# A change to a kernel

A Trainium2 kernel in Tile. Each change is traced through the code before it is run; then its result is given, and at the end why.

## The inputs

From the reference program:

~~~python
D_MODEL = 2048
BATCH = 1
SEQ = 256
DEPTH = 2
DEC_BATCH = 8
DEC_SEQ = 16
PAST_LEN = 128
CHUNK = 64
Q_BLOCK = 64
HEAD_DIM = 128
ATT_WIDTH = D_MODEL // 2
CONV_WIDTH = D_MODEL // 4
POOL_WIDTH = D_MODEL // 4
N_HEADS = ATT_WIDTH // HEAD_DIM
N_KV_HEADS = 2
KV_WIDTH = N_KV_HEADS * HEAD_DIM
N_IDX_HEADS = 16
IDX_DIM = 64
TOPK_MAX = 256
ROPE_THETA = 10000.0
CONV_K = 31
POOL_WINDOWS = (2, 4, 8, 16)
N_POOL_GROUPS = 4
POOL_GROUP = POOL_WIDTH // N_POOL_GROUPS
POOL_HIST = 15
PLE_DIM = 256
EPS = 1e-6
_SPLITS = (("q", ATT_WIDTH), ("k", KV_WIDTH), ("v", KV_WIDTH), ("qi", N_IDX_HEADS * IDX_DIM),
           ("ki", IDX_DIM), ("wi", N_IDX_HEADS), ("g_att", ATT_WIDTH), ("glu", 2 * CONV_WIDTH),
           ("g_conv", CONV_WIDTH), ("pool_in", POOL_WIDTH), ("g_pool", POOL_WIDTH))
N_IN = 2 * ATT_WIDTH + 2 * KV_WIDTH + N_IDX_HEADS * IDX_DIM + IDX_DIM + N_IDX_HEADS + 3 * CONV_WIDTH + 2 * POOL_WIDTH
kernel_name = "hybrid_stream_dsa_conv_pool"
def setup_inputs(seed: int = 0) -> dict:
    key = jax.random.key(seed)
    ks = jax.random.split(key, 24)
    nrm = lambda k, shape, s: jax.random.normal(k, shape, jnp.float32) * s
    return {
        "x_prompt": nrm(ks[0], (BATCH, SEQ, D_MODEL), 1.0),
        "x_sample": nrm(ks[1], (DEC_BATCH, DEC_SEQ, D_MODEL), 1.0),
        "p_prompt": nrm(ks[2], (DEPTH, BATCH, SEQ, PLE_DIM), 1.0),
        "p_sample": nrm(ks[3], (DEPTH, DEC_BATCH, DEC_SEQ, PLE_DIM), 1.0),
        "cache_k": nrm(ks[4], (DEPTH, DEC_BATCH, PAST_LEN, N_KV_HEADS, HEAD_DIM), 1.0),
        "cache_v": nrm(ks[5], (DEPTH, DEC_BATCH, PAST_LEN, N_KV_HEADS, HEAD_DIM), 1.0),
        "cache_kidx": nrm(ks[6], (DEPTH, DEC_BATCH, PAST_LEN, IDX_DIM), 1.0),
        "state_conv": nrm(ks[7], (DEPTH, DEC_BATCH, CONV_K - 1, CONV_WIDTH), 0.5),
        "state_pool": nrm(ks[8], (DEPTH, DEC_BATCH, POOL_HIST, POOL_WIDTH), 1.0),
        "norm_mix": 1.0 + nrm(ks[9], (DEPTH, D_MODEL), 0.05),
        "w_in": nrm(ks[10], (DEPTH, D_MODEL, N_IN), D_MODEL ** -0.5),
        "conv_w": nrm(ks[11], (DEPTH, CONV_K, CONV_WIDTH), CONV_K ** -0.5),
        "conv_b": nrm(ks[12], (DEPTH, CONV_WIDTH), 0.02),
        "conv_ln_g": 1.0 + nrm(ks[13], (DEPTH, CONV_WIDTH), 0.05),
        "conv_ln_b": nrm(ks[14], (DEPTH, CONV_WIDTH), 0.02),
        "conv_pw": nrm(ks[15], (DEPTH, CONV_WIDTH, CONV_WIDTH), CONV_WIDTH ** -0.5),
        "pool_w": nrm(ks[16], (DEPTH, N_POOL_GROUPS, POOL_GROUP, POOL_GROUP), POOL_GROUP ** -0.5),
        "pool_scale": 1.0 + nrm(ks[17], (DEPTH, POOL_WIDTH), 0.1),
        "w_out": nrm(ks[18], (DEPTH, D_MODEL, D_MODEL), D_MODEL ** -0.5),
        "norm_ple": 1.0 + nrm(ks[19], (DEPTH, D_MODEL), 0.05),
        "w_ple_gate": nrm(ks[20], (DEPTH, D_MODEL, D_MODEL), D_MODEL ** -0.5),
        "w_ple_proj": nrm(ks[21], (DEPTH, PLE_DIM, D_MODEL), PLE_DIM ** -0.5),
        "norm_final": 1.0 + nrm(ks[22], (D_MODEL,), 0.05),
    }
def setup_inputs(seed=0):
    import zlib
    import numpy as np
    out = dict(_drawn_inputs(seed))
    spreads = {}
    factors = {'conv_b': 4.811, 'conv_ln_g': 3.655, 'conv_ln_b': 8.0, 'norm_ple': 3.759}
    for name, (base, spread) in spreads.items():
        noise = np.random.default_rng([zlib.crc32(name.encode()), seed]).standard_normal(out[name].shape)
        drawn = base * np.exp(spread * noise) if base else spread * noise
        out[name] = __import__('jax').numpy.asarray(drawn.astype(out[name].dtype))
    for name, factor in factors.items():
        out[name] = (out[name] * factor).astype(out[name].dtype)
    return out
~~~

## The kernel

This version passes the check below. Parts that the changes do not touch are left out, as marked.

~~~python
from collections import deque
from contextlib import ExitStack
import concourse.bass as bass
import concourse.tile as tile
from concourse import mybir
from concourse._compat import with_exitstack
F32 = mybir.dt.float32
F32R = mybir.dt.float32r
BF16 = mybir.dt.bfloat16
AF = mybir.ActivationFunctionType
OP = mybir.AluOpType
AX = mybir.AxisListType.X
DEPTH = 2
D = 2048
KD = 16
TP = 256
NB = 8
TS = 16
N = TP + NB * TS
PAST = 128
KS = PAST + TS
EPS = 1e-6
CK = 31
WINDOWS = (2, 4, 8, 16)
HIST = 15
NEG = -3.0e38
# ... lines 27 to 40 stand in the diff
    nc = tc.nc
    V, A, G, T, S = nc.vector, nc.scalar, nc.gpsimd, nc.tensor, nc.sync
    const = ctx.enter_context(tc.tile_pool(name="const", bufs=1))
    wpool = ctx.enter_context(tc.tile_pool(name="w", bufs=1))
    act = ctx.enter_context(tc.tile_pool(name="act", bufs=1))
    psum = ctx.enter_context(tc.tile_pool(name="ps", bufs=1, space=bass.MemoryType.PSUM))
    dram = ctx.enter_context(tc.tile_pool(name="dr", bufs=1, space=bass.MemoryType.DRAM))
    pieces = []
    def add_piece(src, n):
        pieces.append((src, n))
    for i in range(4):
        add_piece(I["wpp"][0, i], 8)
    for l in range(DEPTH):
        at = 0
        for n, (kind, _) in enumerate(ORDER):
            if n == POOL_AT:
                add_piece(I["poolw"][l], 4)
            if n == CONV_AT:
                add_piece(I["convpw"][l, 0], 8)
                add_piece(I["convpw"][l, 1], 8)
            for _ in range(4 if kind == "v" else 2):
                add_piece(I["win"][l, at], 8)
                at += 1
        for i in range(32):
            add_piece(I["wout"][l, i], 8)
        for m in range(KD):
            if l > 0 and m % 4 == 0:
                add_piece(I["wpp"][l, m // 4], 8)
            add_piece(I["wple"][l, 2 * m], 8)
            add_piece(I["wple"][l, 2 * m + 1], 8)
    W = {}
# ... lines 72 to 78 stand in the diff
            src, n = pieces[i]
            r = wpool.tile([128, 8 * 128], F32, name="wraw", tag="wraw", bufs=RAWS)
            S.dma_start(out=r[:, :n * 128], in_=src)
            raw[i] = r
            st["dma"] += 1
    def w_split(upto):
        while st["split"] < min(upto, len(pieces)):
            i = st["split"]
            w_dma(i + 1)
            n = pieces[i][1] * 128
            r = raw.pop(i)
# ... lines 90 to 96 stand in the diff
        i = st["use"]
        st["use"] += 1
        w_split(i + 1)
        return W.pop(i)
    def w_ahead():
# ... lines 102 to 116 stand in the diff
        return vecs[:, l * 184 + off: l * 184 + off + n]
    NM, NP, CB, LG, LB, PS, CW, NF = 0, 16, 32, 36, 40, 44, 48, 172
    def tmp(shape=(128, N), name="t", bufs=6, dt=F32):
        return act.tile(list(shape), dt, name=name, tag="tmp" if name == "t" else name, bufs=bufs)
    def bank(tag):
        return psum.tile([128, 512], F32, name=tag, tag=tag, bufs=4)
    def stats(sumsq, n, out):
        ps = bank("sd")
        for i in range(3):
            T.matmul(ps[:, i:i + 1], sumsq.t[:, 128 * i:128 * i + 128], ones[:, 0:1], start=True, stop=True)
# ... lines 127 to 138 left out
        ps = bank("sd")
        for i in range(3):
            T.transpose(ps[:, 128 * i:128 * i + 128], y[:, i:i + 1].to_broadcast([128, 128]), ident)
        rb = act.tile([128, N], F32, name="rb", tag="rb", bufs=2)
        V.tensor_copy(rb, ps[:, :N])
        out["col"] = y
        out["rb"] = rb
    def split_scaled(x, g, hi, lo):
        A.activation(hi, x, AF.Copy, scale=g)
        V.scalar_tensor_tensor(lo, x, g, hi.bitcast(F32), OP.mult, OP.subtract)
    def split(x, hi, lo):
        A.activation(hi, x, AF.Copy)
        V.tensor_tensor(lo, x, hi.bitcast(F32), OP.subtract)
    class SumSq:
# ... lines 153 to 159 stand in the diff
            else:
# ... lines 161 to 167 stand in the diff
        def __init__(self, gen):
            self.g = gen
            self.done = False
        def step(self):
# ... lines 172 to 191 left out
        T.matmul(ps, hi_w, hx, start=first, stop=False)
        T.matmul(ps, hi_w, lx, start=False, stop=False)
        T.matmul(ps, lo_w, hx, start=False, stop=last)
    def mstep(xs, evac, gate):
        ps = bank("mm")
        for h in range(2):
            w_ahead()
            hi, lo = w_next()
            for j in range(8):
                k = 8 * h + j
                mm3(ps[:, :N], hi[:, 128 * j:128 * j + 128], lo[:, 128 * j:128 * j + 128], xs[k][0], xs[k][1],
                    k == 0, k == KD - 1)
# ... lines 204 to 206 left out
        pending.append(lambda: evac(ps))
    def ple_proj(i, phi, plo, put):
        w_ahead()
        hi, lo = w_next()
        for j in range(4):
            ps = bank("sd")
            for k in range(2):
                c = slice(256 * j + 128 * k, 256 * j + 128 * k + 128)
# ... lines 215 to 221 stand in the diff
        S.dma_start(out=t, in_=I["pT"][0, :, k])
        praw.append(t)
# ... lines 224 to 230 stand in the diff
        split(praw[k], phi[k], plo[k])
    xs, xt = [], []
    ss = SumSq()
    def x_in(k):
        x = buf("B", "hl"[k // 8], k % 8, f"x{k}", F32)
        S.dma_start(out=x, in_=I["xT"][k])
        xt.append(x)
    def x_split(k):
        hi = buf("A", "h", k, f"xh0_{k}")
        lo = buf("A", "l", k, f"xl0_{k}")
        split_scaled(xt[k], vec(0, NM + k), hi, lo)
        xs.append((hi, lo))
    x_dram = dram.tile([KD, 128, N], F32, name="x_dram")
    pp_dram = dram.tile([KD, 128, N], F32, name="pp_dram")
    def pp_out(m, ps):
        t = tmp()
        if m % 2:
            A.activation(t, ps[:, :N], AF.Copy)
        else:
            V.tensor_copy(t, ps[:, :N])
        S.dma_start(out=pp_dram[m], in_=t)
    for i in range(4):
        ple_proj(i, phi, plo, pp_out)
        for k in range(4 * i, 4 * i + 4):
# ... lines 255 to 270 stand in the diff
    for l in range(DEPTH):
        last = l == DEPTH - 1
        cur, oth = ("A", "B") if l % 2 == 0 else ("B", "A")
        flags = set()
        R = {}
        with ExitStack() as mixctx:
            mix = mixctx.enter_context(tc.tile_pool(name=f"mix{l}", bufs=1))
            def mt(shape, tag, bufs=1, dt=F32, name=None):
                return mix.tile(list(shape), dt, name=name or tag, tag=tag, bufs=bufs)
            tabs = {}
            def load_tab(i):
                tabs[i] = mt([128, 2, N], "tab", name=f"tab{i}")
# ... lines 283 to 289 stand in the diff
                S.dma_start(out=t, in_=I["selh"])
                A.activation(selh, t, AF.Copy)
            kiAB = mt([128, 2, N], "kipt", name="kiAB")
            G.memset(kiAB, 0.0)
            kT = [mt([128, N], f"kT{g}") for g in range(2)]
            Vt = mt([128, 3, 256], "Vt")
            qi = [buf(oth, "h", 8 + t, f"qi{l}_{t}", F32) for t in range(8)]
            qis = mt([128, NB, 8, TS], "qis", name="qis")
            qas = mt([128, NB, 8, TS], "qas")
            q = [buf(oth, "l", 8 + h, f"q{l}_{h}", F32) for h in range(8)]
            cacc = [None] * 4
            po = [None] * 4
            cat = {}
# ... lines 303 to 316 stand in the diff
            wi_s = mt([128, 2, NB], "wi_s")
            def ev_t0(ps):
                scale_tab(0)
                cosI, sinI = tabs[0][:, 0], tabs[0][:, 1]
                V.scalar_tensor_tensor(wiT, ps[96:112, :N], 1.0 / 32, R["rb"][96:112], OP.mult, OP.mult)
# ... lines 322 to 329 stand in the diff
                S.dma_start(out=O["kidx"][l, 0:32], in_=kiAB[0:32, 0, :])
                S.dma_start(out=O["kidx"][l, 32:64], in_=kiAB[64:96, 0, :])
                flags.add("t0")
            def ev_qi(t):
                def f(ps):
                    rope(ps, tabs[0][:, 0], tabs[0][:, 1], qi[t], qis[:, :, t, :])
                    if t == 7:
                        flags.add("qi")
                        load_tab(1)
                        scale_tab(1)
                return f
            def ev_k(g):
                def f(ps):
                    rope(ps, tabs[1][:, 0], tabs[1][:, 1], kT[g])
                    S.dma_start(out=O["k"][l, g], in_=kT[g])
                return f
            def ev_q(h):
                def f(ps):
                    rope(ps, tabs[1][:, 0], tabs[1][:, 1], q[h], qas[:, :, h, :])
                    flags.add(f"q{h}")
                return f
            u_t = {}
            def ev_gb(m):
                def f(ps):
                    t = tmp()
                    V.tensor_tensor(t, ps[:, :N], R["rb"], OP.mult)
                    th = mt([128, N], "gth", name="gth")
                    A.activation(th, t, AF.Tanh, scale=0.5)
                    R["gth"] = th
                return f
# ... lines 360 to 368 stand in the diff
                    t = tmp()
# ... lines 370 to 381 stand in the diff
                for m in range(4):
                    while f"ga{m}" not in flags:
                        yield
# ... lines 385 to 416 stand in the diff
                yield
                ln = {}
                yield from stats(ss, 512, ln)
# ... lines 420 to 423 left out
                for m in range(4):
                    d = tmp()
                    V.tensor_tensor(d, cacc[m], ln["rb"], OP.mult)
                    y = mt([128, N], "lnt", bufs=3)
                    A.activation(y, d, AF.Identity, bias=vec(l, LB + m), scale=vec(l, LG + m))
                    th = tmp()
                    A.activation(th, y, AF.Tanh, scale=0.5)
                    sv = mt([128, N], "lnt", bufs=3)
                    V.scalar_tensor_tensor(sv, th, 1.0, y, OP.add, OP.mult)
                    hi = buf(oth, "h", 4 + m, f"yh{l}_{m}")
                    lo = buf(oth, "h", 8 + m, f"yl{l}_{m}")
                    split(sv, hi, lo)
                    ys.append((hi, lo))
                    yield
                R["ys"] = ys
                flags.add("convy")
# ... lines 440 to 452 stand in the diff
                    V.tensor_tensor(u[:, HIST:HIST + TP], ps[:, :TP], R["rb"][:, :TP], OP.mult)
                    V.tensor_tensor(us[:, :, HIST:], ps[:, TP:N].rearrange("p (b j) -> p b j", b=NB), rbs, OP.mult)
                    S.dma_start(out=O["poolp"][l, g], in_=u[:, TP:TP + HIST])
                    S.dma_start(out=O["pools"][l, g], in_=u[:, HIST + TP:])
                    src = u
# ... lines 458 to 468 stand in the diff
                    ssv = src[:, HIST + TP:].rearrange("p (b j) -> p b j", b=NB)
                    V.tensor_tensor(r[:, :w - 1], src[:, HIST:HIST + w - 1], invc[:, :w - 1], OP.mult)
                    V.tensor_tensor(r[:, :w - 1], r[:, :w - 1], u[:, HIST:HIST + w - 1], OP.subtract)
                    V.scalar_tensor_tensor(r[:, w - 1:TP], src[:, HIST + w - 1:HIST + TP], 1.0 / w,
                                           u[:, HIST + w - 1:HIST + TP], OP.mult, OP.subtract)
                    V.scalar_tensor_tensor(r[:, TP:].rearrange("p (b j) -> p b j", b=NB), ssv[:, :, HIST:], 1.0 / w,
                                           us[:, :, HIST:], OP.mult, OP.subtract)
                    hi = buf(oth, "h", g, f"rh{l}_{g}")
                    lo = buf(oth, "l", g, f"rl{l}_{g}")
                    split(r, hi, lo)
                    r_t[g] = (hi, lo)
                return f
            def gate_out(ps, k, src, mul, half=False):
                g = tmp()
                V.scalar_tensor_tensor(g, ps[:, :N], 0.5, R["rb"], OP.mult, OP.mult)
                th = tmp()
# ... lines 485 to 488 left out
                V.scalar_tensor_tensor(c, src, mul, sg, OP.mult, OP.mult)
                hi = buf(oth, "h", k, f"ch{l}_{k}")
                A.activation(hi, c, AF.Copy)
                lo = buf(oth, "l", k, f"cl{l}_{k}")
                V.tensor_tensor(lo, c, hi.bitcast(F32), OP.subtract)
                cat[k] = (hi, lo)
            def ev_gp(g):
                return lambda ps: gate_out(ps, g, po[g], vec(l, PS + g))
            def ev_gc(m):
                return lambda ps: gate_out(ps, 4 + m, R["oc"][m], 0.5)
            def ev_gt(h):
# ... lines 500 to 506 stand in the diff
            masks = mt([128, KS], "masks", dt=BF16)
            def topk(work, n):
                v8 = mt([128, 8], "v8", bufs=2)
                for i in range(0, n, 8):
                    V.max(v8, work)
                    if n - i < 8:
                        V.memset(v8[:, n - i:], TAKEN)
                    V.match_replace(out=work, in_to_replace=v8, in_values=work, imm_value=TAKEN)
                    if i + 8 < n:
# ... lines 516 to 521 stand in the diff
                ps = bank("sd")
# ... lines 523 to 534 stand in the diff
                    yield
                for qt in range(2):
                    nk = 128 * (qt + 1)
                    acc = mt([128, TP], "sc", bufs=2)[:, :nk]
                    for t in range(8):
                        ps = bank("sd")
                        T.matmul(ps[:, :2 * nk].rearrange("p (a k) -> p a k", a=2),
                                 qi[t][:, 128 * qt:128 * qt + 128], kiAB[:, :, :nk], start=True, stop=True)
                        rl = mt([128, 512], "rp", bufs=2, name="rl")
                        A.activation(rl[:, :2 * nk], ps[:, :2 * nk], AF.Relu)
                        for j in range(2):
                            w = wi_tok[:, qt, 2 * t + j:2 * t + j + 1]
                            if t == 0 and j == 0:
                                V.tensor_scalar(acc, rl[:, :nk], w, None, OP.mult)
                            else:
                                V.scalar_tensor_tensor(acc, rl[:, j * nk:j * nk + nk], w, acc, OP.mult, OP.add)
                        yield
                    V.memset(acc[0:64, nk - 64:nk], NEG)
                    yield from topk(acc, 64)
                    V.tensor_scalar(maskp[qt], acc, TAKEN, OFF, OP.not_equal, OP.mult)
                    yield
                scp = bank("sd")
# ... lines 557 to 563 stand in the diff
                             stop=(b == NB - 1))
                kb = load_ki(0)
                yield
                before = None
                for b in range(NB):
                    nxt = load_ki(b + 1) if b + 1 < NB else None
                    ps = bank("sd")
                    T.matmul(ps[:, :2 * KS].rearrange("p (a k) -> p a k", a=2), qis[:, b].rearrange("p t j -> p (t j)"), kb,
                             start=True, stop=True)
                    if before is not None:
                        add_s(b - 1, before)
                    rl = mt([128, 512], "rp", bufs=2, name="rls")
# ... lines 576 to 582 stand in the diff
                flags.add("idx")
                sc = mt([128, TP], "sc", bufs=2)[:, :KS]
                V.tensor_copy(sc, scp[:, :KS])
                yield from topk(sc, KS // 4)
                V.tensor_scalar(masks, sc, TAKEN, OFF, OP.not_equal, OP.mult)
                def soft_p(qt, hp):
                    nk = 128 * (qt + 1)
                    g = hp // 2
                    ps = bank("sd")
                    for i in range(2):
# ... lines 593 to 600 stand in the diff
                    for i in range(2):
                        A.activation(p[:, i * nk:i * nk + nk], ps[:, i * nk:i * nk + nk], AF.Exp,
                                     bias=mx[:, i:i + 1], scale=SCALE, accum_out=sm[:, i:i + 1])
                    V.reciprocal(sm, sm)
                    for i in range(2):
                        V.tensor_scalar(p[:, i * nk:i * nk + nk], p[:, i * nk:i * nk + nk], sm[:, i:i + 1], None, OP.mult)
# ... lines 607 to 622 left out
                for g in range(2):
                    while f"q{4 * g + 3}" not in flags:
                        yield
                    for qt in range(2):
                        pt = mt([128, 2, 4, 128], "kipt", name="pt")
# ... lines 628 to 634 left out
                    yield
                def load_s(b):
                    c0 = TP + TS * b
# ... lines 638 to 644 stand in the diff
                    S.dma_start(out=vb, in_=I["cv"][l, b])
                    vn = vbn[0:TS, b % 2, 256:512]
                    S.dma_start(out=vn, in_=Vt[TS * b:TS * b + TS, 2, :])
                    return vb, vn
                def soft_s(b, kb):
                    ps = bank("sd")
                    T.matmul(ps[:, :KS], selh[:, b, :], masks, start=True, stop=False, skip_group_check=True)
# ... lines 652 to 659 stand in the diff
                    A.activation(p, ps[:, :KS], AF.Exp, bias=mx, scale=SCALE, accum_out=sm)
                    V.reciprocal(sm, sm)
                    V.tensor_scalar(p, p, sm, None, OP.mult)
                    return p
                def trans_s(p):
                    ps = bank("sd")
                    T.transpose(ps[:, 0:128], p[:, 0:128], ident)
                    T.transpose(ps[0:TS, 128:256], p[:, 128:KS], ident)
                    t = tmp()
                    pa, pn = t[:, 0:128], t[0:TS, 128:256]
                    A.activation(pa, ps[:, 0:128], AF.Copy)
                    A.activation(pn, ps[0:TS, 128:256], AF.Copy)
# ... lines 672 to 693 left out
            def v_step(gate):
                outs = [bank("mm")[:, 0:256] for _ in range(3)]
                for pc in range(4):
                    w_ahead()
                    hi, lo = w_next()
# ... lines 699 to 717 left out
            def pool_mm():
                hi, lo = w_next()
# ... lines 720 to 725 left out
            def conv_mm():
# ... lines 727 to 732 left out
                for m in range(4):
                    ps = bank("sd")
                    for k in range(4):
                        hi, lo = (a, b)[m // 2]
# ... lines 737 to 745 left out
            gate = lambda: "rb" in R
            evs = {"t0": lambda i: ev_t0, "qi": ev_qi, "k": ev_k, "q": ev_q, "gb": ev_gb, "ga": ev_ga, "pi": ev_pi,
                   "gp": ev_gp, "gc": ev_gc, "gt": ev_gt}
            stat_track = stats(ss, D, R)
            for n, (kind, i) in enumerate(ORDER):
                if n == POOL_AT:
                    pool_mm()
                if n == CONV_AT:
                    conv_mm()
                if kind == "v":
                    v_step(gate)
# ... lines 757 to 764 stand in the diff
            run_pending(gate)
        with ExitStack() as xctx:
            xp = xctx.enter_context(tc.tile_pool(name=f"x{l}", bufs=1))
            x = []
            for k in range(KD):
                t = xp.tile([128, N], F32, name=f"xr{l}_{k}", tag=f"xr{k}")
                S.dma_start(out=t, in_=I["xT"][k] if l == 0 else x_dram[k])
                x.append(t)
# ... lines 773 to 780 left out
            ss = SumSq()
            ys = [None] * KD
            def ev_out(m):
                def f(ps):
                    V.tensor_tensor(x[m], x[m], ps[:, :N], OP.add)
                    hi = buf(cur, "h", m, f"ph{l}_{m}")
                    lo = buf(cur, "l", m, f"pl{l}_{m}")
                    split_scaled(x[m], vec(l, NP + m), hi, lo)
                    ys[m] = (hi, lo)
                    ss.add(x[m])
# ... lines 791 to 797 left out
            ss2 = SumSq()
            xs2 = [None] * KD
            pps = {}
            def pp_keep(m, ps):
                pps[m] = xp.tile([128, N], F32, name="ppt", tag="ppt", bufs=6)
                A.activation(pps[m], ps[:, :N], AF.Copy)
            def ev_ple(m):
                def f(ps):
                    t = tmp()
                    V.tensor_tensor(t, ps[:, :N], R2["rb"], OP.mult)
                    th = tmp()
                    A.activation(th, t, AF.Tanh, scale=0.5)
# ... lines 810 to 816 stand in the diff
                        S.dma_start(out=x_dram[m], in_=x[m])
                        hi = buf(oth, "h", m, f"nh{l}_{m}")
                        lo = buf(oth, "l", m, f"nl{l}_{m}")
                        split_scaled(x[m], vec(l + 1, NM + m), hi, lo)
                        xs2[m] = (hi, lo)
                return f
            for m in range(KD):
                if l == 0:
                    pps[m] = xp.tile([128, N], F32, name="ppt", tag="ppt", bufs=6)
                    S.dma_start(out=pps[m], in_=pp_dram[m])
# ... lines 827 to 833 left out
            ss = ss2
            if last:
                RF = {}
                for _ in stats(ss, D, RF):
                    pass
                for k in range(KD):
                    eng = G if k % 3 == 2 else V
                    eng.tensor_tensor(x[k], x[k], RF["rb"], OP.mult)
                    S.dma_start(out=O["y"][k], in_=x[k])
# ... lines 843 to 858 stand in the diff
    pos = np.concatenate([np.arange(TP), PAST + np.tile(np.arange(TS), NB)]).astype(f)
    def table(half):
        e = (-np.arange(half, dtype=f) / f(half)).astype(f)
# ... lines 862 to 871 stand in the diff
    for n, w in (("q", 1024), ("k", 256), ("v", 256), ("qi", 1024), ("ki", 64), ("wi", 16), ("g_att", 1024),
                 ("glu", 1024), ("g_conv", 512), ("pool_in", 512), ("g_pool", 512)):
        off[n] = o
        o += w
    a = np.arange(128)
    half = np.concatenate([np.arange(32), 64 + np.arange(32), 32 + np.arange(32), 96 + np.arange(32)])
    start = {"q": off["q"], "k": off["k"], "gt": off["g_att"], "ga": off["glu"], "gb": off["glu"] + 512,
             "gc": off["g_conv"], "pi": off["pool_in"], "gp": off["g_pool"]}
    cols = []
    for kind, i in ORDER:
        if kind == "t0":
            cols.append(np.concatenate([off["ki"] + np.arange(32), off["ki"] + np.arange(32), off["ki"] + 32 + np.arange(32),
# ... lines 884 to 891 left out
def kernel(**inputs):
# ... lines 893 to 907 left out
    for (kind, i), cols in zip(ORDER, _columns()):
# ... lines 909 to 917 left out
    pw = g["conv_pw"].reshape(DEPTH, 4, 128, 4, 128).transpose(0, 2, 3, 1, 4)
    a["convpw"] = c(pw.reshape(DEPTH, 128, 2, 1024).transpose(0, 2, 1, 3))
    a["poolw"] = c(g["pool_w"].transpose(0, 2, 1, 3).reshape(DEPTH, 128, 512))
    ck = g["cache_kidx"].transpose(0, 1, 3, 2)
    z = np.zeros((DEPTH, NB, 32, PAST), f)
    k1, k2 = ck[:, :, :32], ck[:, :, 32:]
    a["ckiT"] = c(np.stack([np.concatenate([k1, z, k2, z], axis=2), np.concatenate([z, k1, z, k2], axis=2)], axis=3))
    a["ckT"] = c(g["cache_k"].transpose(0, 1, 4, 3, 2))
    a["cv"] = c(g["cache_v"].reshape(DEPTH, NB, PAST, 256))
    sc = np.zeros((DEPTH, 4, 128, NB, CK - 1 + TS), f)
    sc[..., :CK - 1] = g["state_conv"].reshape(DEPTH, NB, CK - 1, 4, 128).transpose(0, 3, 4, 1, 2)
    a["cstate"] = sc.reshape(DEPTH, 4, 128, -1)
# ... lines 930 to 936 stand in the diff
    for l in range(DEPTH):
# ... lines 938 to 944 stand in the diff
    outs = {"y": (KD, 128, N), "k": (DEPTH, 2, 128, N), "v": (DEPTH, 3, 128, 256), "kidx": (DEPTH, 64, N),
            "convp": (DEPTH, 4, 128, CK - 1), "convs": (DEPTH, 4, 128, NB * (CK - 1 + TS)),
            "poolp": (DEPTH, 4, 128, HIST), "pools": (DEPTH, 4, 128, NB * (HIST + TS))}
    nc = bacc.Bacc("TRN2", target_bir_lowering=False, num_devices=1)
    arrays = {f"in_{n}_dram": v for n, v in a.items()}
    I = {n: nc.dram_tensor(f"in_{n}_dram", v.shape, mybir.dt.from_np(v.dtype), kind="ExternalInput").ap()
         for n, v in a.items()}
    O = {n: nc.dram_tensor(f"out_{n}_dram", s, F32, kind="ExternalOutput").ap() for n, s in outs.items()}
    with tile.TileContext(nc, schedule_with_timeline_sim=True) as tc:
        hybrid_kernel(tc, I, O)
    r = run_bass_kernel_spmd(nc, [arrays], core_ids=[0]).results[0]
    o = {n: np.asarray(r[f"out_{n}_dram"]) for n in outs}
# ... lines 957 to 963 left out
    ps = o["pools"].reshape(DEPTH, 512, NB, HIST + TS)[..., TS:].transpose(0, 2, 3, 1)
# ... lines 965 to 972 left out
~~~

## The check

Each version is built for the chip and then run in the instruction-level simulator with its race detector on. The run must end, and the outputs must be finite and agree with the reference within bounds. A version can fail by a data race, a semaphore race, a deadlock, NaN or inf, wrong values, a read of memory that it has not written, or a refusal by the build. The simulator fills memory that was never written with NaN and refuses most reads of bytes that still belong to an earlier tile. Tile gives a tile its slot at its first write; tiles of one tag take their slots in the order in which the code first writes them, while other ready work may be reordered; a deadlock over slots is found when the kernel is built.

## Change 1, to the kernel above

~~~diff
--- before.py
+++ after.py
@@ -27,14 +27,13 @@
 TAKEN = -3.3e38
 OFF = -1.0e30
 SCALE = 128 ** -0.5
-UW = (CK - 1) + TP + NB * (CK - 1 + TS)
+HALO = CK - 1
 PW = HIST + TP + NB * (HIST + TS)
-ORDER = ([("t0", 0)] + [("qi", t) for t in range(8)] + [("pi", g) for g in (3, 2, 1, 0)]
-         + [("gb", 0), ("ga", 0), ("v", 0), ("gb", 1), ("ga", 1), ("k", 0), ("k", 1), ("q", 0), ("q", 1),
-            ("gb", 2), ("ga", 2), ("q", 2), ("q", 3), ("gb", 3), ("ga", 3), ("q", 4), ("q", 5), ("q", 6), ("q", 7)]
+ORDER = ([("t0", 0), ("gb", 0), ("ga", 0)] + [("qi", t) for t in range(8)] + [("gb", 1), ("ga", 1), ("v", 0)]
+         + [("pi", g) for g in (3, 2, 1, 0)] + [("k", 0), ("k", 1), ("gb", 2), ("ga", 2)] + [("q", h) for h in range(4)]
+         + [("gb", 3), ("ga", 3)] + [("q", h) for h in range(4, 8)]
          + [("gp", g) for g in range(4)] + [("gc", g) for g in range(4)] + [("gt", h) for h in range(8)])
-ON_POOL = {5, 7}
-POOL_AT = ORDER.index(("gb", 1))
+POOL_AT = ORDER.index(("gb", 3))
 CONV_AT = ORDER.index(("gc", 0))
 @with_exitstack
 def hybrid_kernel(ctx, tc, I, O):
@@ -72,7 +71,6 @@
     raw = {}
     st = {"dma": 0, "split": 0, "use": 0}
     RAWS, PARTS = 3, 4
-    on_pool = ON_POOL
     def w_dma(upto):
         while st["dma"] < min(upto, len(pieces)):
             i = st["dma"]
@@ -90,7 +88,7 @@
             hi = wpool.tile([128, 8 * 128], F32R, name="whi", tag="whi", bufs=PARTS)
             lo = wpool.tile([128, 8 * 128], F32R, name="wlo", tag="wlo", bufs=PARTS)
             A.activation(hi[:, :n], r[:, :n], AF.Copy)
-            (G if i in on_pool else V).tensor_tensor(lo[:, :n], r[:, :n], hi[:, :n].bitcast(F32), OP.subtract)
+            V.tensor_tensor(lo[:, :n], r[:, :n], hi[:, :n].bitcast(F32), OP.subtract)
             W[i] = (hi, lo)
             st["split"] += 1
     def w_next():
@@ -102,15 +100,12 @@
         i = st["use"]
         w_split(i + PARTS - 1)
         w_dma(i + PARTS - 1 + RAWS)
-    cst = const.tile([128, 1152], F32, name="cst")
+    cst = const.tile([128, 752], F32, name="cst")
     ident = cst[:, 0:128]
     selw = cst[:, 128:368]
-    emat = cst[:, 368:624]
-    dmask = cst[:, 624:752]
-    invc = cst[:, 752:768]
-    vecs = cst[:, 768:768 + 2 * 184]
+    invc = cst[:, 368:384]
+    vecs = cst[:, 384:384 + 2 * 184]
     ones = const.tile([128, 128], F32, name="ones")
-    onesm = const.tile([128, 128], F32, name="onesm")
     identb = const.tile([128, 128], BF16, name="identb")
     selh = const.tile([128, NB, 128], BF16, name="selh")
     def vec(l, off, n=1):
@@ -153,7 +148,7 @@
         def __init__(self):
             self.n = 0
             self.t = None
-        def add(self, x, eng=None, q=None):
+        def add(self, x, q=None):
             if self.t is None:
                 self.t = act.tile([128, N], F32, name="ss", tag="ss", bufs=2)
                 A.activation(self.t, x, AF.Square)
@@ -161,7 +156,7 @@
                 if q is None:
                     q = tmp()
                 A.activation(q, x, AF.Square)
-                (eng or G).tensor_tensor(self.t, self.t, q, OP.add)
+                V.tensor_tensor(self.t, self.t, q, OP.add)
     def buf(which, part, k, name, dt=F32R):
         return act.tile([128, N], dt, name=name, tag=f"{which}{part}{k}", bufs=1)
     class Track:
@@ -215,7 +210,6 @@
                 mm3(ps[:, :N], hi[:, c], lo[:, c], phi[k], plo[k], k == 0, k == 1)
             put(4 * i + j, ps)
     V.memset(ones, 1.0)
-    G.memset(onesm, 1.0 / 512)
     phi, plo, praw = [], [], []
     for k in range(2):
         t = buf("B", "h", 10 + k, f"praw{k}", F32)
@@ -224,7 +218,7 @@
         if k == 0:
             w_dma(1)
     w_dma(2)
-    S.dma_start(out=cst[:, 768:], in_=I["cst"][:, 768:])
+    S.dma_start(out=cst[:, 384:], in_=I["cst"][:, 384:])
     for k in range(2):
         phi.append(buf("B", "h", 8 + k, f"phi0_{k}"))
         plo.append(buf("B", "l", 8 + k, f"plo0_{k}"))
@@ -255,16 +249,12 @@
             x_in(k)
         for k in range(4 * i, 4 * i + 4):
             x_split(k)
-    S.dma_start(out=cst[:, :768], in_=I["cst"][:, :768])
+    S.dma_start(out=cst[:, :384], in_=I["cst"][:, :384])
     V.tensor_copy(identb, ident)
     def square_gen():
         for k in range(KD):
             q = buf("B", "l", 10 + k % 6, f"sq{k}", F32)
-            if k % 3 == 1:
-                G.tensor_tensor(q, xt[k], xt[k], OP.mult)
-                G.tensor_tensor(ss.t, ss.t, q, OP.add)
-            else:
-                ss.add(xt[k], V if k % 3 == 2 else G, q)
+            ss.add(xt[k], q)
             if k == 7:
                 yield
     tracks.append(Track(square_gen()))
@@ -283,7 +273,7 @@
                 S.dma_start(out=tabs[i], in_=I["tab"][i])
             def scale_tab(i):
                 for j in range(2):
-                    G.tensor_tensor(tabs[i][:, j], tabs[i][:, j], R["rb"], OP.mult)
+                    V.tensor_tensor(tabs[i][:, j], tabs[i][:, j], R["rb"], OP.mult)
             load_tab(0)
             if l == 0:
                 t = mt([128, NB, 128], "qas", name="selhf")
@@ -303,14 +293,15 @@
             def rope(ps, c, s, out, outs=None):
                 a = tmp()
                 b = tmp()
-                V.tensor_tensor(b[0:64], ps[64:128, :N], s[64:128], OP.mult)
-                V.tensor_tensor(b[64:128], ps[0:64, :N], s[0:64], OP.mult)
+                A.activation(b[0:64], ps[64:128, :N], AF.Copy)
+                A.activation(b[64:128], ps[0:64, :N], AF.Copy)
                 V.tensor_tensor(a, ps[:, :N], c, OP.mult)
+                V.tensor_tensor(b, b, s, OP.mult)
                 if outs is None:
-                    G.tensor_tensor(out, a, b, OP.add)
+                    V.tensor_tensor(out, a, b, OP.add)
                 else:
-                    G.tensor_tensor(out[:, :TP], a[:, :TP], b[:, :TP], OP.add)
-                    G.tensor_tensor(outs, a[:, TP:].rearrange("p (b j) -> p b j", b=NB),
+                    V.tensor_tensor(out[:, :TP], a[:, :TP], b[:, :TP], OP.add)
+                    V.tensor_tensor(outs, a[:, TP:].rearrange("p (b j) -> p b j", b=NB),
                                     b[:, TP:].rearrange("p (b j) -> p b j", b=NB), OP.add)
             wiT = mt([16, N], "gth", name="wiT")
             wi_tok = mt([128, 2, 16], "wi_tok")
@@ -322,8 +313,10 @@
                 a = tmp()
                 b = tmp()
                 V.tensor_tensor(a[0:96], ps[0:96, :N], cosI[0:96], OP.mult)
-                V.tensor_tensor(b[0:32], ps[64:96, :N], sinI[64:96], OP.mult)
-                V.tensor_tensor(b[64:96], ps[0:32, :N], sinI[0:32], OP.mult)
+                A.activation(b[0:32], ps[64:96, :N], AF.Copy)
+                A.activation(b[64:96], ps[0:32, :N], AF.Copy)
+                for r in (0, 64):
+                    V.tensor_tensor(b[r:r + 32], b[r:r + 32], sinI[r:r + 32], OP.mult)
                 for r in (0, 64):
                     V.tensor_tensor(kiAB[r:r + 32, 0, :], a[r:r + 32], b[r:r + 32], OP.add)
                     V.tensor_copy(kiAB[r + 32:r + 64, 1, :], kiAB[r:r + 32, 0, :])
@@ -360,9 +353,10 @@
             def pre_ga(m):
                 if m >= 2:
                     drain(lambda: f"conv{m - 2}" in flags)
-                u = mt([128, UW], "up", bufs=2, name="u")
-                G.memset(u[:, 0:30], 0.0)
-                S.dma_start(out=u[:, 30 + TP:], in_=I["cstate"][l, m])
+                u = mt([128, 24, HALO + TS], "up", bufs=2, name="u")
+                G.memset(u[:, 0, 0:30], 0.0)
+                G.memset(u[:, 1, 0:14], 0.0)
+                S.dma_start(out=u[:, 16:].rearrange("p b j -> p (b j)"), in_=I["cstate"][l, m])
                 u_t[m] = u
             def ev_ga(m):
                 def f(ps):
@@ -370,12 +364,12 @@
                     V.scalar_tensor_tensor(t, ps[:, :N], 0.5, R["rb"], OP.mult, OP.mult)
                     th = R["gth"]
                     u = u_t[m]
-                    us = u[:, 30 + TP:].rearrange("p (b j) -> p b j", b=NB)
-                    V.scalar_tensor_tensor(u[:, 30:30 + TP], th[:, :TP], 1.0, t[:, :TP], OP.add, OP.mult)
-                    V.scalar_tensor_tensor(us[:, :, 30:46], th[:, TP:].rearrange("p (b j) -> p b j", b=NB), 1.0,
-                                           t[:, TP:].rearrange("p (b j) -> p b j", b=NB), OP.add, OP.mult)
-                    S.dma_start(out=O["convp"][l, m], in_=u[:, TP:TP + 30])
-                    S.dma_start(out=O["convs"][l, m], in_=u[:, 30 + TP:])
+                    V.scalar_tensor_tensor(u[:, :, 30:46], th.rearrange("p (b j) -> p b j", b=24), 1.0,
+                                           t.rearrange("p (b j) -> p b j", b=24), OP.add, OP.mult)
+                    A.activation(u[:, 1:16, 14:30], u[:, 0:15, 30:46], AF.Copy)
+                    A.activation(u[:, 2:16, 0:14], u[:, 0:14, 32:46], AF.Copy)
+                    S.dma_start(out=O["convp"][l, m], in_=u[:, 15, 16:46])
+                    S.dma_start(out=O["convs"][l, m], in_=u[:, 16:].rearrange("p b j -> p (b j)"))
                     flags.add(f"ga{m}")
                 return f
             def conv_gen():
@@ -385,32 +379,26 @@
                     acc = buf(oth, "l", 4 + m, f"ca{l}_{m}", F32)
                     cacc[m] = acc
                     u = u_t[m]
-                    us = u[:, 30 + TP:].rearrange("p (b j) -> p b j", b=NB)
-                    as_ = acc[:, TP:].rearrange("p (b j) -> p b j", b=NB)
+                    av = acc.rearrange("p (b j) -> p b j", b=24)
                     for j in range(CK):
                         w = vec(l, CW + m * CK + j)
                         if j == 0:
-                            cb = vec(l, CB + m)
-                            V.tensor_scalar(acc[:, :TP], u[:, 0:TP], w, cb, OP.mult, OP.add)
-                            A.activation(as_, us[:, :, 0:16], AF.Identity, bias=cb, scale=w)
+                            V.tensor_scalar(av, u[:, :, 0:16], w, vec(l, CB + m), OP.mult, OP.add)
                         else:
-                            V.scalar_tensor_tensor(acc[:, :TP], u[:, j:j + TP], w, acc[:, :TP], OP.mult, OP.add)
-                            ct = mt([128, NB, TS], "ct", bufs=2)
-                            A.activation(ct, us[:, :, j:j + 16], AF.Copy, scale=w)
-                            G.tensor_tensor(as_, as_, ct, OP.add)
+                            V.scalar_tensor_tensor(av, u[:, :, j:j + 16], w, av, OP.mult, OP.add)
                         if j % 4 == 3:
                             yield
                     flags.add(f"conv{m}")
                 s = mt([128, N], "lnt", bufs=3)
                 s2 = mt([128, N], "lnt", bufs=3)
-                G.tensor_tensor(s, cacc[0], cacc[1], OP.add)
+                V.tensor_tensor(s, cacc[0], cacc[1], OP.add)
                 V.tensor_tensor(s2, cacc[2], cacc[3], OP.add)
-                G.tensor_tensor(s, s, s2, OP.add)
+                V.tensor_tensor(s, s, s2, OP.add)
                 yield
                 ps = bank("sd")
-                T.matmul(ps[:, :N], onesm, s, start=True, stop=True)
+                T.matmul(ps[:, :N], ones, s, start=True, stop=True)
                 for m in range(4):
-                    V.tensor_tensor(cacc[m], cacc[m], ps[:, :N], OP.subtract)
+                    V.scalar_tensor_tensor(cacc[m], ps[:, :N], -1.0 / 512, cacc[m], OP.mult, OP.add)
                 ss = SumSq()
                 for m in range(4):
                     ss.add(cacc[m])
@@ -440,13 +428,14 @@
             r_t = {}
             p_t = {}
             def pre_pi(g):
-                u = mt([128, PW], "up", bufs=2, name="pu")
+                u = mt([128, PW], "lnt", bufs=3, name="pu")
                 G.memset(u[:, 0:HIST], 0.0)
                 S.dma_start(out=u[:, HIST + TP:], in_=I["pstate"][l, g])
                 p_t[g] = u
             def ev_pi(g):
                 def f(ps):
                     w = WINDOWS[g]
+                    pre_pi(g)
                     u = p_t[g]
                     us = u[:, HIST + TP:].rearrange("p (b j) -> p b j", b=NB)
                     rbs = R["rb"][:, TP:].rearrange("p (b j) -> p b j", b=NB)
@@ -458,11 +447,8 @@
                     d = 1
                     while d < w:
                         dst = mt([128, PW], "lnt", bufs=3, name="pps")
-                        ssv = src[:, HIST + TP:].rearrange("p (b j) -> p b j", b=NB)
-                        dsv = dst[:, HIST + TP:].rearrange("p (b j) -> p b j", b=NB)
                         lo = 2 * d - 1
-                        G.tensor_tensor(dst[:, lo:HIST + TP], src[:, lo:HIST + TP], src[:, lo - d:HIST + TP - d], OP.add)
-                        G.tensor_tensor(dsv[:, :, lo:], ssv[:, :, lo:], ssv[:, :, lo - d:HIST + TS - d], OP.add)
+                        V.tensor_tensor(dst[:, lo:], src[:, lo:], src[:, lo - d:PW - d], OP.add)
                         src = dst
                         d *= 2
                     r = tmp()
@@ -500,7 +486,7 @@
                 def f(ps):
                     if h == 0:
                         drain(lambda: "att" in flags)
-                    G.tensor_copy(q[h][:, TP:].rearrange("p (b j) -> p b j", b=NB), qas[:, :, h, :])
+                    A.activation(q[h][:, TP:].rearrange("p (b j) -> p b j", b=NB), qas[:, :, h, :], AF.Copy)
                     gate_out(ps, 8 + h, q[h], 1.0)
                 return f
             maskp = [mt([128, 128 * (i + 1)], f"maskp{i}", dt=BF16) for i in range(2)]
@@ -516,6 +502,8 @@
                         v8 = mt([128, 8], "v8", bufs=2)
                         if i % 16 == 8:
                             yield
+            em = mt([128, 384], "rp", bufs=2, name="em")
+            S.dma_start(out=em, in_=I["em"])
             def att_gen():
                 while "t0" not in flags:
                     yield
@@ -523,12 +511,12 @@
                 for i in range(2):
                     T.transpose(ps[:, 16 * i:16 * i + 16], wiT[:, 128 * i:128 * i + 128], ident[0:16, 0:16])
                 for j in range(2):
-                    T.matmul(ps[:, 128 + 128 * j:256 + 128 * j], emat[0:16, 128 * j:128 * j + 128], wiT[:, TP:],
+                    T.matmul(ps[:, 128 + 128 * j:256 + 128 * j], em[0:16, 128 * j:128 * j + 128], wiT[:, TP:],
                              start=True, stop=True)
                 V.tensor_copy(wi_tok.rearrange("p a b -> p (a b)"), ps[:, 0:32])
                 w2 = mt([128, 2, 128], "rp", bufs=2, name="w2")
                 V.tensor_tensor(w2, ps[:, 128:384].rearrange("p (j c) -> p j c", j=2),
-                                dmask[:, None, :].to_broadcast([128, 2, 128]), OP.mult)
+                                em[:, None, 256:384].to_broadcast([128, 2, 128]), OP.mult)
                 V.tensor_reduce(wi_s.rearrange("p a b -> p (a b)"),
                                 w2.rearrange("p j (b c) -> p (j b) c", b=NB), axis=AX, op=OP.add)
                 while "qi" not in flags:
@@ -557,7 +545,7 @@
                 def load_ki(b):
                     kb = mt([128, 2, KS], "kb", bufs=2, name="kib")
                     S.dma_start(out=kb[:, :, :PAST], in_=I["ckiT"][l, b])
-                    G.tensor_copy(kb[:, :, PAST:], kiAB[:, :, TP + TS * b:TP + TS * b + TS])
+                    A.activation(kb[:, :, PAST:], kiAB[:, :, TP + TS * b:TP + TS * b + TS], AF.Copy)
                     return kb
                 def add_s(b, rl):
                     T.matmul(scp[:, :KS], selw[:, 112 - TS * b:240 - TS * b], rl[:, :KS], start=(b == 0),
@@ -576,7 +564,7 @@
                     for j in range(2):
                         V.tensor_scalar(rl[:, j * KS:j * KS + KS], ps[:, j * KS:j * KS + KS], 0.0,
                                         wi_s[:, j, b:b + 1], OP.max, OP.mult)
-                    G.tensor_tensor(rl[:, :KS], rl[:, :KS], rl[:, KS:2 * KS], OP.add)
+                    V.tensor_tensor(rl[:, :KS], rl[:, :KS], rl[:, KS:2 * KS], OP.add)
                     before, kb = rl, nxt
                     yield
                 add_s(NB - 1, before)
@@ -593,8 +581,8 @@
                         o = ps[:, i * nk:i * nk + nk]
                         T.matmul(o, q[2 * hp + i][:, 128 * qt:128 * qt + 128], kT[g][:, :nk], start=True, stop=False)
                         T.matmul(o, identb, maskp[qt], start=False, stop=True)
-                    mx = mt([128, 2], "mx", bufs=3)
-                    sm = mt([128, 2], "sm", bufs=3)
+                    mx = mt([128, 2], "mx", bufs=2)
+                    sm = mt([128, 2], "sm", bufs=2)
                     V.tensor_reduce(mx, ps[:, :2 * nk].rearrange("p (a k) -> p a k", a=2), axis=AX, op=OP.max)
                     V.tensor_scalar(mx, mx, -SCALE, None, OP.mult)
                     p = mt([128, 512], "rp", bufs=2, name="pp")[:, :2 * nk]
@@ -638,7 +626,7 @@
                     kb = mt([128, 2, KS], "kb", bufs=2, name="kkb")
                     S.dma_start(out=kb[:, :, :PAST], in_=I["ckT"][l, b])
                     for g in range(2):
-                        G.tensor_copy(kb[:, g, PAST:], kT[g][:, c0:c0 + TS])
+                        A.activation(kb[:, g, PAST:], kT[g][:, c0:c0 + TS], AF.Copy)
                     return kb
                 def load_v(b):
                     vb = vbn[:, b % 2, 0:256]
@@ -652,8 +640,8 @@
                     for g in range(2):
                         T.matmul(ps[64 * g:64 * g + 64, :KS], qas[:, b, 4 * g:4 * g + 4].rearrange("p h j -> p (h j)"), kb[:, g, :],
                                  start=False, stop=True, skip_group_check=True)
-                    mx = mt([128, 2], "mx", bufs=3, name="mxs")[:, 0:1]
-                    sm = mt([128, 2], "sm", bufs=3, name="sms")[:, 0:1]
+                    mx = mt([128, 2], "mx", bufs=2, name="mxs")[:, 0:1]
+                    sm = mt([128, 2], "sm", bufs=2, name="sms")[:, 0:1]
                     V.tensor_reduce(mx, ps[:, :KS], axis=AX, op=OP.max)
                     V.tensor_scalar(mx, mx, -SCALE, None, OP.mult)
                     p = mt([128, 512], "rp", bufs=2, name="pps")[:, :KS]
@@ -757,8 +745,6 @@
                     continue
                 if kind == "ga":
                     pre_ga(i)
-                if kind == "pi":
-                    pre_pi(i)
                 mstep(xs, evs[kind](i), gate)
                 if n < 2:
                     next(stat_track, None)
@@ -810,7 +796,7 @@
                     v = tmp()
                     V.scalar_tensor_tensor(v, th, 1.0, pps.pop(m), OP.add, OP.mult)
                     V.scalar_tensor_tensor(x[m], v, 0.5, x[m], OP.mult, OP.add)
-                    ss2.add(x[m], V if m >= KD - 2 else G)
+                    ss2.add(x[m])
                     if last:
                         A.activation(x[m], x[m], AF.Copy, scale=vec(0, NF + m) if m < 12 else vec(1, NF + m - 12))
                     else:
@@ -843,16 +829,17 @@
 def _constants():
     import numpy as np
     f = np.float32
-    c = np.zeros((128, 768), f)
+    c = np.zeros((128, 384), f)
+    em = np.zeros((128, 384), f)
     c[:, 0:128] = np.eye(128)
     r = np.arange(128)
     for p in range(128):
         c[p, 128 + 112 + p % 16] = 1
     for h in range(16):
         t, j = divmod(h, 2)
-        c[h, 368 + 128 * j + 16 * t:368 + 128 * j + 16 * t + 16] = 1
-    c[:, 624:752] = (r[:, None] % 16 == r[None, :] % 16)
-    c[:, 752:768] = f(1) / (np.arange(16) + 1).astype(f)
+        em[h, 128 * j + 16 * t:128 * j + 16 * t + 16] = 1
+    em[:, 256:384] = (r[:, None] % 16 == r[None, :] % 16)
+    c[:, 368:384] = f(1) / (np.arange(16) + 1).astype(f)
     selh = np.zeros((128, NB, 128), f)
     for b in range(NB):
         selh[:, b, :] = (r[:, None] // 16 == b) & (r[:, None] % 16 == r[None, :] % 16)
@@ -862,10 +849,10 @@
         freq = (10000.0 ** e.astype(np.float64)).astype(f)
         ang = (freq[:, None] * pos[None, :]).astype(f).astype(np.float64)
         ang = np.tile(ang, (128 // half, 1))
-        sign = np.where(r < 64, 1.0, -1.0)[:, None]
+        sign = np.where(r < 64, -1.0, 1.0)[:, None]
         return np.cos(ang).astype(f), (np.sin(ang) * sign).astype(f)
     tab = np.stack([*table(32), *table(64)], axis=1)
-    return c, selh, np.ascontiguousarray(tab.reshape(128, 2, 2, N).transpose(1, 0, 2, 3))
+    return c, em, selh, np.ascontiguousarray(tab.reshape(128, 2, 2, N).transpose(1, 0, 2, 3))
 def _columns():
     import numpy as np
     off, o = {}, 0
@@ -930,7 +917,7 @@
     sp = np.zeros((DEPTH, 4, 128, NB, HIST + TS), f)
     sp[..., :HIST] = g["state_pool"].reshape(DEPTH, NB, HIST, 4, 128).transpose(0, 3, 4, 1, 2)
     a["pstate"] = sp.reshape(DEPTH, 4, 128, -1)
-    cst, selh, tab = _constants()
+    cst, a["em"], selh, tab = _constants()
     col = lambda v: v.reshape(-1, 128).T
     parts = [cst]
     nf = col(g["norm_final"])
@@ -938,7 +925,7 @@
         cw = g["conv_w"][l].reshape(CK, 4, 128).transpose(2, 1, 0).reshape(128, 4 * CK)
         parts += [col(g["norm_mix"][l]), col(g["norm_ple"][l]), col(g["conv_b"][l]), col(g["conv_ln_g"][l]),
                   col(g["conv_ln_b"][l]), col(g["pool_scale"][l]), cw]
-        parts.append(nf[:, :12] if l == 0 else np.concatenate([nf[:, 12:], np.zeros((128, 24), f)], axis=1))
+        parts.append(nf[:, :12] if l == 0 else np.concatenate([nf[:, 12:], np.zeros((128, 8), f)], axis=1))
     a["cst"] = c(np.concatenate(parts, axis=1))
     a["selh"] = selh
     a["tab"] = tab
~~~

### Trace

1. The hunks in the diff's order.
 - Constants: `UW` goes, `HALO` is 30, `ORDER` is rearranged, `POOL_AT` is the index of `("gb", 3)`.
 - Weight split: `lo` on V only.
 - `cst` 1152→752 columns; `emat`, `dmask` and `onesm` leave.
 - `SumSq.add(x, q)`; squares, `scale_tab`, `rope`, `ev_t0`: G work goes to V or A, with the `sin` sign flipped.
 - `u`: [128, 24, 46], tag "up", bufs 2; conv over 24 blocks, "ct" gone; mean through `ones`.
 - `pu`: tag "lnt", made inside `ev_pi`; running sums over the whole row.
 - `em`: tag "rp", by DMA; `mx`/`sm` bufs 2; copies into `kb` and `q` on A.
 - Host: `_constants`, `cst`, padding of 8.

2. Constants. `vecs` is 384 to 384+368 = 752. Host parts: 384, then 16+16+4+4+4+4+124+12 = 184, then 172+4+8 = 184; total 752. Both DMAs split at 384. `selw` is 128:368 and its ones stand at 240 + p%16; `invc` is 368:384. `vec(1, NF + m - 12)` reads columns 172 to 175, the four real ones. Every column has a writer.

3. `ORDER`. t0 is 0, gb0 1, ga0 2, qi 3–10, gb1 11, ga1 12, v 13, pi 14–17, k 18–19, gb2 20, ga2 21, q0–q3 22–25, gb3 26, ga3 27. `POOL_AT` is 26. The piece list and the consuming loop test the same `n == POOL_AT`, so weight order agrees. `pool_mm` at 26 follows pi at 17 by nine steps. How `r_t` is consumed there is left out.

4. Does early gb0 trap `wiT`? Both use tag "gth" with one slot. `wiT` is written in `ev_t0`; `th` of gb0 may be traced before `att_gen` reads `wiT`, if t0 and gb0 are evacuated together once "rb" exists. The loop of `run_pending` is left out, so the worst order is taken: `th` needs `wiT` released, hence two transposes and two matmuls traced later. Those need `ident`, `em` and an "sd" bank. Gb0's "mm" bank is freed by the V multiply into `t`, and ga0's by its own V multiply; neither needs `th`. Two "tmp" slots of six stay held. `conv_gen` after ga0 issues only V work and no "sd" bank before m = 3. Nothing the transposes need depends on `th`, and other ready work may be reordered, so no cycle closes.

5. `em` on "rp". It is written by `S.dma_start(out=em, in_=I["em"])` before any other "rp" tile, read by the matmuls and by the `w2` multiply. `w2` takes the second slot; the next `rl` takes the slot `em` leaves. Host `em[h, 128*j+16*t...]` keeps the old columns less 368, and 256:384 is the old mask. `a["em"]` is set before `I` is built.

6. Is the halo complete? Block b, column i holds token 16b−30+i. Columns 14:30 of blocks 1–15 come from 30:46 of blocks 0–14: token 16b−16 on, right. Columns 0:14 of blocks 2–15 come from 32:46 of blocks 0–13: token 16b−30, which is index 2 of block b−2, right. Block 0 has 0:30 zeroed; block 1 has 0:14 zeroed and 14:30 copied. Blocks 16–23 come from `cstate`. Tap 0 reads 0:16, tap 15 reads 15:31, tap 30 reads 30:46, all written. `convp` from block 15, 16:46, is tokens 226–255. The A copies write columns below 30 and read columns from 30 on.

7. "up" slots: `u` of m = 2 waits on m = 0, and `pre_ga(2)` drains "conv0" first. "ga0" is flagged long before step 21, so the drain can end.

8. "lnt" in `ev_pi` for w = 16: `pu` lives to the end, and four `pps` rotate through the two other slots. The third needs the first's slot, free after the second is written; the Tile scheduler takes any free slot, so `pu` does not block it. `conv_gen` reaches its own "lnt" tiles only after "ga3", which is evacuated after all pi.

9. Whole-row sums: `src[:, lo:]`, `src[:, lo - d:PW - d]`. At d = 1 lo = 1; d = 2 lo = 3 reads from 1; d = 8 lo = 15 reads from 7, where the d = 4 stage started. No unwritten column is read. Across sample borders the first columns of a segment mix, but results are used from column 15 on, and a window of at most 16 ending there begins at column 0 or later. Values hold.

10. Rope signs. Before, `b[0:64] = ps[64:128]*s[64:128]` with sign −1; now row r < 64 carries −1 itself. `b[64:128]` gets +1. Angles repeat every 32 or 64 rows, so rows r and r+64 share them. In `ev_t0`, rows 0:32 and 64:96 are scaled, and rows 32:64 of `b` are never read. V's SBUF inputs now start in the same quadrant. A and V both read this PSUM bank; the PSUM page warns that such overlapping reads collide, but Tile serializes two engines on one bank of a tensor.

11. Mean: `ones` gives the column sum, and −1/512 times it plus `cacc` is the centred value. One PSUM input, as VectorE requires.

12. `ss.add(xt[k], q)`: k = 0 allocates `ss.t`, later k squares into `q` and adds. A first-call `q` is never written nor read. `mx` and `sm` are finished inside `soft_p` and `soft_s`, so two slots suffice.

13. Space. "up" grows from 2×2624 to 2×4416 bytes, +3584. Saved: `cst` 1600, `onesm` 512, "ct" 1024, `mx`/`sm` 64; 3200 in all. Net +384 bytes per partition. Visible tiles sum to about 211,500 against 212,992 usable by the Trainium skill's SBUF page; the allocations of `vbn` and of `stats` are left out, so no exact total can be formed. This remains the main doubt.

14. Operands. A writes `kb[:, :, PAST:]` as [128, 2, 16] and `q[h]` as [128, 8, 16], all SBUF F32. `rl` adds on V in place over equal ranges. No PSUM operand moves to G.

15. Weighing. No wrong index, sign or unwritten byte was found. The riskiest new access is `th` on "gth" before `wiT` is read, closed because the transposes of `wiT` need only `ident`, `em` and a bank. What could still fail is a build refusal for space, 384 bytes above the passing kernel, or a slot cycle in unseen lines. The forecast is a pass.

Verdict before the run: it passes the check (chance of passing: 80 in 100).

### Result

The version passed the check.

## Why change 1 passed

A near version deadlocked:

~~~text
DeadlockException: Deadlock detected!
Tile vbn_3809 (needed by I-3987, InstDMACopy from kernel.py::632) is waiting for a slot of tag 'qis' of pool 'mix0' (bufs=1); all of that tag's slots are held by qis_410.
Tile pps_1792 (needed by I-1793, InstTensorTensor from kernel.py::450) is waiting for a slot of tag 'lnt' of pool 'mix0' (bufs=3); all of that tag's slots are held by pps_1790, pu_1662, pu_1752.
Tile mm_2224 (needed by I-2231, InstMatmult from kernel.py::187) is waiting for a slot of tag 'mm' (without tag= or offset=, a tile's tag is its name) of pool 'ps' (bufs=4); all of that tag's slots are held by mm_1862, mm_1964, mm_2055, mm_2143.
[cut]
~~~

From that version to this one:

~~~diff
--- before.py
+++ after.py
@@ -436,4 +436,5 @@
                 def f(ps):
                     w = WINDOWS[g]
+                    pre_pi(g)
                     u = p_t[g]
                     us = u[:, HIST + TP:].rearrange("p (b j) -> p b j", b=NB)
@@ -745,6 +746,4 @@
                 if kind == "ga":
                     pre_ga(i)
-                if kind == "pi":
-                    pre_pi(i)
                 mstep(xs, evs[kind](i), gate)
                 if n < 2:
~~~

The tight place is tag "lnt" with `bufs=3`, which now also holds `pu`. In `ev_pi`, `pu` stays live to the end because `r` reads `u`. Each sum needs `src` and `dst` together. That is three slots at the peak, for windows 4, 8 and 16.

The line that keeps it at three is `pre_pi(g)` inside `f(ps)`. `mstep` only queues the evacuation, `pending.append(lambda: evac(ps))`, so a call before `mstep` puts the next group's `G.memset(u[:, 0:HIST], 0.0)` ahead of the current group's sums. Inside `f`, a group's `pu` is first written after the sums of the groups evacuated before it.

The near version called `pre_pi(i)` before `mstep`. Its message names the result: `pps_1792` waits while "lnt" is held by `pps_1790`, `pu_1662` and `pu_1752`. The sum needs a second `pps` slot, the second `pu` holds it, and that `pu` is released only by its own later evacuation. Likely these are groups 3 and 2; the message prints no group. The waits on "qis" and "mm" are likely consequences.

The rule, slots given at first write and in code order within a tag, is stated in the check. The slot holders come from the message. The earlier kernel kept `pu` on "up", apart from the sums.

On a chip. No chip run of this version is shown, and a pass in the simulator leaves that open.

The trace in hindsight. Step 8 decided it, counting one `pu` and two slots for `pps`; it never asked what an earlier `pre_pi` would hold, so the real risk was only half closed.

Step 1 is false in "`ev_t0`: G work goes to V or A": the changed `ev_t0` lines were V multiplies, now A copies plus V multiplies.

Step 13 is right on the change, 3584 − 3200 = 384 bytes, but its "about 211,500" is false: the visible tiles give 212,544, because tag "kipt" also holds `pt`, 4096 bytes against the 3072 of `kiAB`. That leaves about 300 bytes under the usable about 208 KiB for what is left out. The pass settles its space doubt; the message shows `vbn` on tag 'qis'.

Step 4 took the worst order because the `run_pending` loop is unseen, and used the reordering that the check allows; the pass settles that no slot cycle was found there. Step 3 left the use of `r_t` open, and step 8 took the evacuation order from unseen lines.

To carry over. When a tile moves to a tag shared with the temporaries of a deferred evacuation, count the tag's live tiles at the peak, including any first written for the next group before that evacuation is issued.
